# A change to a kernel

A Trainium2 kernel in raw Bass. Each change is traced through the code before it is run; then its result is given, and at the end why.

## The inputs

From the reference program:

~~~python
D_MODEL = 1024
BATCH = 1
SEQ = 512
DEPTH = 1
LRU_HEADS = 8
LRU_BLOCK = D_MODEL // 8
D_LRU = LRU_HEADS * LRU_BLOCK
CONV_GROUPS = 4
D_CONV = CONV_GROUPS * (D_MODEL // 8)
D_MIX = D_LRU + D_CONV
D_IN = 2 * D_LRU + 3 * D_CONV
IN_SPLITS = (D_LRU, 2 * D_LRU, 2 * D_LRU + D_CONV, 2 * D_LRU + 2 * D_CONV)
LRU_CONV_W = 4
LRU_PADS = ((LRU_CONV_W - 1, 0), (0, LRU_CONV_W - 1))
LRU_C = 8.0
SHORT_CONV_W = 3
PEER_HEADS = 8
PEER_QDIM = 256
PEER_HALF = PEER_QDIM // 2
N_KEYS = 128
N_EXPERTS = N_KEYS * N_KEYS
PEER_TOPK = 16
PEER_CHUNK = 128
LN_EPS = 1e-5
RMS_EPS = 1e-6
ALPHA = (2.0 * DEPTH) ** 0.25
BETA = (8.0 * DEPTH) ** -0.25
kernel_name = "hymba_griffin_shortconv_peer_encoder_block"
_drawn_inputs = setup_inputs
def setup_inputs(seed: int = 0) -> dict:
    key = jax.random.key(seed)
    ks = jax.random.split(key, 28)
    f32 = jnp.float32
    L = DEPTH
    def nrm(k, shape, scale):
        return jax.random.normal(k, shape, f32) * scale
    a0 = jax.random.uniform(ks[10], (L, 2, D_LRU), f32, minval=0.9, maxval=0.999)
    p = a0 ** (1.0 / LRU_C)
    lam = jnp.log(p) - jnp.log1p(-p)
    return {
        "x": nrm(ks[0], (BATCH, SEQ, D_MODEL), 1.0),
        "ln_emb_g": 1.0 + nrm(ks[1], (D_MODEL,), 0.02),
        "ln_emb_b": nrm(ks[2], (D_MODEL,), 0.02),
        "w_in": nrm(ks[3], (L, D_MODEL, D_IN), D_MODEL ** -0.5),
        "lru_conv_w": nrm(ks[4], (L, 2, LRU_CONV_W, D_LRU), LRU_CONV_W ** -0.5),
        "lru_conv_b": nrm(ks[5], (L, 2, D_LRU), 0.01),
        "lru_wa": nrm(ks[6], (L, 2, LRU_HEADS, LRU_BLOCK, LRU_BLOCK), LRU_BLOCK ** -0.5),
        "lru_ba": nrm(ks[7], (L, 2, D_LRU), 0.01),
        "lru_wx": nrm(ks[8], (L, 2, LRU_HEADS, LRU_BLOCK, LRU_BLOCK), LRU_BLOCK ** -0.5),
        "lru_bx": nrm(ks[9], (L, 2, D_LRU), 0.01),
        "lru_lambda": lam,
        "conv_w": nrm(ks[11], (L, SHORT_CONV_W, D_CONV), SHORT_CONV_W ** -0.5),
        "norm_lru_g": 1.0 + nrm(ks[12], (L, D_LRU), 0.02),
        "norm_conv_g": 1.0 + nrm(ks[13], (L, D_CONV), 0.02),
        "w_out": nrm(ks[14], (L, D_MIX, D_MODEL), BETA * D_MIX ** -0.5),
        "ln1_g": 1.0 + nrm(ks[15], (L, D_MODEL), 0.02),
        "ln1_b": nrm(ks[16], (L, D_MODEL), 0.02),
        "peer_wq": nrm(ks[17], (L, D_MODEL, PEER_HEADS * PEER_QDIM), D_MODEL ** -0.5),
        "peer_k1": nrm(ks[18], (L, N_KEYS, PEER_HALF), PEER_HALF ** -0.5),
        "peer_k2": nrm(ks[19], (L, N_KEYS, PEER_HALF), PEER_HALF ** -0.5),
        "peer_u": nrm(ks[20], (L, N_EXPERTS, D_MODEL), D_MODEL ** -0.5),
        "peer_v": nrm(ks[21], (L, N_EXPERTS, D_MODEL), BETA),
        "ln2_g": 1.0 + nrm(ks[22], (L, D_MODEL), 0.02),
        "ln2_b": nrm(ks[23], (L, D_MODEL), 0.02),
    }
def setup_inputs(seed=0):
    import zlib
    import numpy as np
    out = dict(_drawn_inputs(seed))
    spreads = {}
    factors = {'lru_ba': 20.279, 'lru_bx': 6.741, 'norm_conv_g': 2.694, 'ln2_g': 7.967, 'ln2_b': 8.217}
    for name, (base, spread) in spreads.items():
        noise = np.random.default_rng([zlib.crc32(name.encode()), seed]).standard_normal(out[name].shape)
        drawn = base * np.exp(spread * noise) if base else spread * noise
        out[name] = __import__('jax').numpy.asarray(drawn.astype(out[name].dtype))
    for name, factor in factors.items():
        out[name] = (out[name] * factor).astype(out[name].dtype)
    return out
~~~

## The kernel

This version passes the check below. Parts that the changes do not touch are left out, as marked.

~~~python
from contextlib import ExitStack
import numpy as np
import concourse.bass as bass
from concourse import mybir
F32 = mybir.dt.float32
F32R = mybir.dt.float32r
BF16 = mybir.dt.bfloat16
U32 = mybir.dt.uint32
I32 = mybir.dt.int32
ALU = mybir.AluOpType
ACT = mybir.ActivationFunctionType
AX = mybir.AxisListType
P = 128
T, D = 512, 1024
TB, KD = T // P, D // P
HALF_D = D // 2
HEADS = 8
CONV = 4
MIX = HEADS + CONV
# ... lines 20 to 22 left out
QH, TOPK = 8, 16
KEYS = 128
SLOTS = QH * TOPK
# ... lines 26 to 28 left out
DT = TB - 1
DTOK = DT * P
QC = 2 * QH
QUERIES_LAST = 3
FIRST = 3
EXTRA = (3, 7, 7)
BESIDE_TOKENS = 16
CLOSING = 9
BY_QUERIES = QC + QUERIES_LAST
MADE = BY_QUERIES + FIRST + sum(EXTRA) + DT * BESIDE_TOKENS + CLOSING
# ... lines 39 to 43 left out
U_FROM = sum(BESIDE) * GATE_TURNS + sum(BETWEEN)
# ... lines 45 to 47 left out
class Chain:
    def __init__(self, eng, sem):
        self.eng, self.sem, self.n = eng, sem, 0
# ... lines 51 to 54 left out
def after(eng, sem, count):
    if not isinstance(count, int) or count > 0:
        eng.wait_ge(sem, count)
def build(nc, a, out, gates_dram, act_dram):
    ctx = ExitStack()
    with ctx:
        sem = lambda name: ctx.enter_context(nc.semaphore(name))
        sb = lambda name, shape, dt=F32: ctx.enter_context(nc.sbuf_tensor(name, shape, dt))
        bank = [ctx.enter_context(nc.psum_tensor(f"bank{i}", [P, 512], F32)) for i in range(8)]
        h = sb("h", [P, TB, D])
        ident = sb("ident", [P, P])
        ones = sb("ones", [P, P])
        iota = sb("iota", [P, KEYS])
        small = sb("small", [P, 3])
        pB = sb("pB", [P, PC_END])
        mixer(nc, a, sem, bank, h, ident, ones, iota, small, pB)
        xhi = sb("xhi", [P, KD, T], F32R)
        xlo = sb("xlo", [P, KD, T], F32R)
        acts = ActPipeline(nc, a, sem, sb, bank, ident, xhi, xlo)
        far = GatherPath(nc, a, sem, sb, h[:, DT, :])
        acts.whole = far.sum[0].rearrange("p (k e) -> p k e", k=KD)
        with ExitStack() as rs:
# ... lines 77 to 86 stand in the diff
        self.gain, self.shift, self.whole, self.hi, self.lo = gain, shift, whole, hi, lo
        self.turned, self.whole_ready, self.hi_ready, self.ready = (sem(f"{name}_{n}") for n in (
            "turned", "whole_ready", "hi_ready", "split"))
    def turn(self, eng, tb, k):
        ins = self.nc.tensor.transpose(self.bank[k][:, tb * P:(tb + 1) * P], self.h[:, tb, k * P:(k + 1) * P],
                                       self.ident[:, :])
        if tb == TB - 1:
            ins.then_inc(self.turned, 1)
    def shape(self, eng, k):
        eng.wait_ge(self.turned, k + 1)
        after(eng, self.ready, k - 1)
# ... lines 98 to 105 left out
def mixer(nc, a, sem, bank, h, ident, ones, iota, small, pB):
    V, S, G = nc.vector, nc.scalar, nc.gpsimd
    with ExitStack() as st:
        sb = lambda name, shape, dt=F32: st.enter_context(nc.sbuf_tensor(name, shape, dt))
# ... lines 110 to 116 left out
        wo = sb("wo", [P, MIX, D])
        y = sb("y", [P, MIX, T])
        ln = sb("ln", [P, 2, D])
# ... lines 120 to 136 left out
        turner = ByChannel(nc, sem, "hT", h, bank, ident, pB[:, PC_EMB_G:PC_EMB_G + KD],
# ... lines 138 to 140 left out
        g_loaded = [sem(f"gate_weights_loaded{i}") for i in range(2)]
# ... lines 142 to 156 left out
        order = []
# ... lines 158 to 163 left out
        n_act = lambda n: sum(not b for b in by_dve[:n + 1])
        n_dve = lambda n: sum(by_dve[:n + 1])
        rows_with = lambda n: range(2 * (n - 3), 2 * (n - 3) + 2) if 3 <= n < 3 + MIX // 2 else ()
        made = list(range(HEADS, MIX)) + list(range(HEADS))
        last = slice((TB - 1) * P, T)
        out_bank = lambda tb, i, half: bank[(4, 0)[i] + 2 * (tb % 2) + half]
        with nc.Block() as block:
            @block.sync
            def _(eng):
                for tb in range(TB):
                    eng.dma_start(h[:, tb, :], a["x"][0, tb * P:(tb + 1) * P, :]).then_inc(x_loaded[tb], 16)
                for n, c in enumerate(order):
                    after(eng, w_lo_ready, n - NW + 1)
# ... lines 177 to 182 left out
            def _(eng):
# ... lines 184 to 192 left out
                G.memset(small[:, 2:3], LN_EPS).then_inc(consts_ready, 1)
# ... lines 194 to 220 left out
                for n in range(2, HX):
                    w_lower(n)
                    if n // 2 <= TB:
# ... lines 224 to 226 left out
                        else:
                            G.tensor_tensor(out=blk, in0=blk, in1=ln[:, 1, :], op=ALU.add).then_inc(h_ready, 1)
# ... lines 229 to 242 left out
            def _(eng):
                rows = lambda r0, n, src: eng.dma_start(prow[r0 % P:r0 % P + n, r0 // P, :], src).then_inc(p_loaded, 16)
# ... lines 245 to 256 left out
                for i, name in enumerate(("ln_emb_g", "ln_emb_b")):
                    eng.dma_start(ln[:, i, :], a[name].partition_broadcast(P)).then_inc(ln_loaded, 16)
                def load_gate_weights(g):
                    for i, name in enumerate(("lru_wa", "lru_wx")):
                        eng.dma_start(wg[:, g % 2, i, :, :], a[name][0, :, g].rearrange("d i j -> i d j")
                                      ).then_inc(g_loaded[g % 2], 16)
                def w_upper(n):
                    if n < len(order):
                        eng.wait_ge(w_loaded[n % NW], 16 * (n // NW + 1))
                        S.activation(w_hi[n % 2][:, :, :], wbuf[n % NW][:, :, :], ACT.Copy).then_inc(w_hi_ready, 1)
# ... lines 267 to 273 left out
                S.activation(pA[:, :], bank[6][:, last], ACT.Copy).then_inc(p_ready, 1)
# ... lines 275 to 278 left out
                S.activation(t16[:, 2, :], t16[:, 1, :], ACT.Exp, scale=-1.0).then_inc(exp_lam, 1)
                def squares(i):
                    eng.wait_ge(y_ready, i + 1)
                    after(eng, sums_done, i - 1)
                    S.activation(sq[:, i % 2, :], y[:, made[i], :], ACT.Square).then_inc(sq_ready, 1)
                def roots(g):
                    for d in range(2):
                        eng.wait_ge(q_ready, 2 * g + d + 1)
                        S.activation(dq[:, d, :], dq[:, d, :], ACT.Sqrt, scale=0.25).then_inc(root_ready, 1)
# ... lines 288 to 291 left out
                for j in range(CONV):
                    for i in range(3):
# ... lines 294 to 296 left out
                        if i == 0:
                            after(eng, y_ready, j)
                            S.activation(dw[:, 0, :], bank[n % 2][:, :], ACT.Copy).then_inc(z_used_act, 1)
# ... lines 300 to 304 left out
                def head_input(g):
# ... lines 306 to 309 left out
                    S.activation(xp[:, g % 2, PAD:PAD + T], bank[n % 2][:, :], ACT.Copy).then_inc(z_used_act, 1)
                head_input(0)
                eng.wait_ge(sp_ready, 1)
                for g in range(HEADS):
# ... lines 314 to 316 left out
                    S.activation(y[:, g, :], bank[n % 2][:, :], ACT.Gelu_apprx_tanh).then_inc(z_used_act, 1)
                    if g + 1 < HEADS:
                        head_input(g + 1)
                    for d in range(2):
# ... lines 321 to 330 left out
                        S.activation(th[:, d, 0, :], da[:, d, :], ACT.Square).then_inc(factors_ready, 1)
# ... lines 332 to 335 left out
            def _(eng):
# ... lines 337 to 457 left out
            def _(eng):
                mm = nc.tensor.matmul
                eng.wait_ge(consts_ready, 1)
                for tb in range(TB):
                    if tb == TB - 1:
                        eng.wait_ge(p_loaded, 12 * 16)
                        nc.tensor.transpose(bank[6][:, last], prow[:, 0, :], ident[:, :])
                        nc.tensor.transpose(bank[7][:, last][:, 0:PC_END], prow[0:PC_END, 1, :],
                                            ident[0:PC_END, 0:PC_END]).then_inc(pT_ready, 1)
# ... lines 467 to 487 left out
                def head_gates(g):
                    eng.wait_ge(g_loaded[g % 2], 32 * (g // 2 + 1))
# ... lines 490 to 539 left out
class ActPipeline:
    UB = 4
    def __init__(self, nc, a, sem, sb, bank, ident, xhi, xlo):
        self.nc, self.bank, self.ident, self.xhi, self.xlo = nc, bank, ident, xhi, xlo
        self.rows = a["peer_u"][0]
        self.raw = [sb(f"u_raw{i}", [P, D]) for i in range(self.UB)]
        self.hi = [sb(f"ut_hi{i}", [P, KD, P], F32R) for i in range(2)]
        self.lo = [sb(f"ut_lo{i}", [P, KD, P], F32R) for i in range(2)]
        self.gel = sb("gel", [P, 2, DTOK])
        self.loaded = [sem(f"u_loaded{i}") for i in range(self.UB)]
        self.turned, self.hi_ready, self.lo_ready = sem("u_transposed"), sem("ut_hi_ready"), sem("ut_lo_ready")
        self.done, self.ready = sem("act_done"), sem("gelu_ready")
        self.stored = [sem(f"act_stored{i}") for i in range(2)]
    def load(self, eng, m, r):
        at = slice(m * P, (m + 1) * P) if isinstance(m, int) else bass.ds(m * P, P)
        eng.dma_start(self.raw[r % self.UB][:, :], self.rows[at, :]).then_inc(self.loaded[r % self.UB], 16)
# ... lines 556 to 558 left out
    def store(self, eng, m, r, act_dram):
        eng.wait_ge(self.ready, m + 1)
        at = slice(m * P, (m + 1) * P) if isinstance(m, int) else bass.ds(m * P, P)
        eng.dma_start(act_dram[at, :], self.gel[:, r % 2, :]).then_inc(self.stored[r % 2], 16)
# ... lines 563 to 575 left out
    def product(self, eng, m, r, b=2, spare=1):
# ... lines 577 to 579 left out
        for k in range(KD):
            for u, x in ((self.hi, self.xhi), (self.hi, self.xlo), (self.lo, self.xhi)):
                ins = self.nc.tensor.matmul(self.bank[b + (r % 2) * spare][:, 0:DTOK], u[r % 2][:, k, :], x[:, k, 0:DTOK],
# ... lines 583 to 588 left out
    def upper_half(self, eng, half, m, r, b, whole=None):
        if half == 0:
            after(eng, self.done, m - 1)
        eng.wait_ge(self.turned, 2 * m + half + 1)
        at = (slice(None), slice(4 * half, 4 * half + 4), slice(None))
        turned = self.bank[b].rearrange("p (k e) -> p k e", k=4)
        ins = self.nc.scalar.activation(self.hi[r % 2][at], turned, ACT.Copy)
        if whole is not None:
            after(eng, self.lo_ready, 2 * m + half - 1)
            ins = self.nc.scalar.activation(whole[:, 4 * half:4 * half + 4, :], turned, ACT.Copy)
        ins.then_inc(self.hi_ready, 1)
    def gelu(self, eng, m, r, b=None):
        eng.wait_ge(self.done, m + 1)
        self.nc.scalar.activation(self.gel[:, r % 2, :], self.bank[2 + r % 2 if b is None else b][:, 0:DTOK],
                                  ACT.Gelu).then_inc(self.ready, 1)
    def gelu_to_store(self, eng, m, r, stores):
        after(eng, self.stored[r % 2], 16 * stores)
        self.gelu(eng, m, r)
    def lower(self, eng, m, r):
        for half in range(2):
            at = (slice(None), slice(4 * half, 4 * half + 4), slice(None))
# ... lines 610 to 618 left out
    def lower_half(self, eng, half, m, r, b):
        at = (slice(None), slice(4 * half, 4 * half + 4), slice(None))
# ... lines 621 to 623 left out
class GatherPath:
    FROM = 3
    def __init__(self, nc, a, sem, sb, x):
        self.nc, self.x = nc, x
        self.tables = (a["peer_u"][0], a["peer_v"][0])
        self.tile = [sb(f"gathered{i}", [P, D]) for i in range(RING)]
        self.index = [sb(f"row_index{i}", [P, 1], I32) for i in range(RING)]
        self.rows = sb("expert_rows", [P, SLOTS], I32)
        self.gate = sb("expert_gates", [P, SLOTS])
        self.act = sb("expert_acts", [P, SLOTS])
        self.gel = sb("expert_gelus", [P, SLOTS])
        self.product = sb("gather_product", [P, D])
        self.sum = [sb(f"gather_sum{i}", [P, D]) for i in range(2)]
        self.listed, self.index_ready = sem("rows_listed"), sem("row_index_ready")
        self.loaded = [sem(f"tile_gathered{i}") for i in range(RING)]
        self.used, self.gelu_ready, self.weights_ready = sem("tile_used"), sem("gather_gelu"), sem("gather_weights")
    def start(self, eng, kind, q, j):
        nc, r = self.nc, j % RING
        k = q - kind * SLOTS
        if not (isinstance(q, int) and q < RING):
            eng.wait_ge(self.used, q + (self.FROM + 1 - RING))
        nc.gpsimd.tensor_copy(self.index[r][:, :], self.rows[:, bass.ds(k, 1)]).then_inc(self.index_ready, 1)
        eng.wait_ge(self.index_ready, 2 * q + 1)
        eng.sem_inc(self.index_ready, 1)
        nc.gpsimd.indirect_dma_start(out=self.tile[r][:, :], out_offset=None, in_=self.tables[kind],
                                     in_offset=bass.IndirectOffsetOnAxis(ap=self.index[r][:, 0:1], axis=0),
                                     ).then_inc(self.loaded[r], 16)
    def use(self, eng, kind, q, j, loads):
# ... lines 652 to 655 left out
        if kind == 0:
            ins = V.scalar_tensor_tensor(out=self.product[:, :], in0=self.tile[r][:, :], scalar=1.0, in1=self.x,
                                         op0=ALU.mult, op1=ALU.mult, accum_out=self.act[:, bass.ds(k, 1)])
        else:
            y = self.sum[j % 2][:, :]
            ins = V.scalar_tensor_tensor(out=y, in0=self.tile[r][:, :], scalar=self.gate[:, bass.ds(k, 1)], in1=y,
                                         op0=ALU.mult, op1=ALU.add)
        ins.then_inc(self.used, 1)
    def weigh(self, eng):
        V = self.nc.vector
        eng.wait_ge(self.gelu_ready, 1)
        V.tensor_tensor(out=self.gate[:, :], in0=self.gate[:, :], in1=self.gel[:, :], op=ALU.mult)
        for y in self.sum:
            ins = V.memset(y[:, :], 0.0)
        ins.then_inc(self.weights_ready, 1)
        eng.wait_ge(self.weights_ready, 1)
# ... lines 672 to 677 stand in the diff
    with ExitStack() as st:
        sb = lambda name, shape, dt=F32: st.enter_context(nc.sbuf_tensor(name, shape, dt))
        NW = 3
        wq = [sb(f"wq{i}", [P, KD, P]) for i in range(NW)]
        wq_hi = [sb(f"wq_hi{i}", [P, KD, P], F32R) for i in range(2)]
        wq_lo = [sb(f"wq_lo{i}", [P, KD, P], F32R) for i in range(2)]
        keys = sb("keys", [P, 2, P])
        keysT = sb("keysT", [P, 2, P])
        qT = sb("qT", [P, 2, T])
        rep = sb("rep", [P, TB, KEYS])
        best = sb("best", [P, 2, TB, TOPK])
        cand = sb("cand", [P, TB, TOPK, TOPK])
        crep = sb("crep", [P, TB, TOPK * TOPK])
        ln = sb("ln1", [P, 2, D])
        turner = ByChannel(nc, sem, "x", h, bank[4:] + bank[:4], ident, pB[:, PC_LN1_G:PC_LN1_G + KD],
# ... lines 693 to 699 left out
        with nc.Block() as block:
            @block.sync
            def _(eng):
                def load_wq(n):
                    after(eng, wq_lo_ready, n - NW + 1)
# ... lines 705 to 711 left out
                for i, name in enumerate(("ln1_g", "ln1_b")):
                    eng.dma_start(ln[:, i, :], a[name][0].partition_broadcast(P)).then_inc(ln_loaded, 16)
                for m in range(UB):
                    acts.load(eng, m, m)
                for n in range(QC):
# ... lines 717 to 719 left out
                    acts.store(eng, n, n, act_dram)
                for m in range(QC, BY_QUERIES):
                    acts.load_ahead(eng, m, m)
                    acts.store(eng, m, m, act_dram)
            @block.scalar
            def _(eng):
                def wq_upper(n):
                    eng.wait_ge(wq_loaded[n % NW], 16 * (n // NW + 1))
                    after(eng, q_done, n - 1)
                    S.activation(wq_hi[n % 2][:, :, :], wq[n % NW][:, :, :], ACT.Copy).then_inc(wq_hi_ready, 1)
# ... lines 730 to 734 left out
                S.activation(keysT[:, :, :], bank[6][:, 0:2 * P].rearrange("p (s k) -> p s k", s=2),
                             ACT.Copy).then_inc(kt_ready, 1)
                acts.upper(eng, 0, 0)
                for n in range(QC):
                    eng.wait_ge(q_done, n + 1)
                    after(eng, s_done, n - 1)
                    S.activation(qT[:, n % 2, :], bank[4 + n % 2][:, :], ACT.Copy).then_inc(qT_ready, 1)
# ... lines 742 to 749 left out
            def _(eng):
                link = Chain(eng, pool_chain)
                for n in range(QC):
# ... lines 753 to 760 left out
                    if 0 < n <= TB:
                        blk = h[:, n - 1, :]
                        link(G.tensor_tensor(out=blk, in0=blk, in1=ln[:, 0, :], op=ALU.mult))
                        link(G.tensor_tensor(out=blk, in0=blk, in1=ln[:, 1, :], op=ALU.add))
# ... lines 765 to 767 left out
            def _(eng):
# ... lines 769 to 772 left out
                def scores(n):
# ... lines 774 to 776 left out
                    after(eng, s_used, n - 1)
# ... lines 778 to 781 left out
                for n in range(QC):
                    eng.wait_ge(wq_lo_ready, n + 1)
                    after(eng, qT_ready, n - 1)
# ... lines 785 to 793 left out
                    if n == 0:
                        eng.wait_ge(keys_loaded, 32)
                        tr(bank[6][:, 0:P], keys[:, 0, :], ident[:, :])
                        tr(bank[6][:, P:2 * P], keys[:, 1, :], ident[:, :]).then_inc(kt_done, 1)
# ... lines 798 to 805 left out
            def _(eng):
# ... lines 807 to 823 left out
                for n in range(QC):
                    q, side = n // 2, n % 2
                    eng.wait_ge(s_done, n + 1)
                    top16(lambda tb: bank[6 + n % 2][:, tb * P:(tb + 1) * P], lambda tb: rep[:, tb, :],
                          lambda tb: best[:, side, tb, :], lambda tb: key[:, tb, q, side, :]).then_inc(s_used, 1)
                    if side == 1:
                        shape = [P, TB, TOPK, TOPK]
                        eng.wait_ge(s_used, n + 1)
                        link(V.tensor_tensor(out=cand[:, :, :, :], in0=best[:, 0, :, :].unsqueeze(3).broadcast_to(shape),
# ... lines 833 to 839 stand in the diff
    LOOPS = P // (2 * NT * PER)
    assert LOOPS == GATE_TURNS and LOOPS * PER == BESIDE_TOKENS
    STEPS = P // NT
    PARTS = 7
    assert min(EXTRA[1:] + (CLOSING,)) >= PARTS - 1
    UB = acts.UB
    extra = lambda tb: EXTRA[tb] if tb >= 0 else FIRST
# ... lines 847 to 853 stand in the diff
        iotab = sb("iotab", [P, TOPK], BF16)
        hit = sb("hit", [P, QH, TOPK, TOPK], BF16)
        sel = sb("sel", [P, 3, SLOTS])
        ex = sb("ex", [P, QH, TOPK])
        total = sb("total", [P, QH])
        selT = sb("selT", [P, 3, P])
        first = sb("first", [P, 2, NT, KEYS])
# ... lines 861 to 868 stand in the diff
        def gathers_beside(tb, j):
            each, at = BESIDE[tb] // PER, sum(BESIDE[:tb]) * LOOPS + sum(BETWEEN[:tb + 1])
            return range(at + j * each, at + (j + 1) * each)
        def beside(eng, tb, step):
            base = first_of(tb)
            for j in range(extra(tb)):
                step(base + j, base + j, None, None)
            if tb < 0:
                return
            with eng.Fori(0, LOOPS) as it:
                for j in range(PER):
                    step(base + extra(tb) + it * PER + j, base + extra(tb) + j, it, j)
            if tb == DT - 1:
                for m in range(MADE - CLOSING, MADE):
                    step(m, m, None, None)
        with nc.Block() as block:
            @block.vector
            def _(eng):
                link = Chain(eng, chain)
                link(V.tensor_copy(iotab[:, :], iota[:, 0:TOPK]))
                heads = [P, QH, TOPK]
                flat = hit[:, :, :, :].rearrange("p q k j -> p (q k) j")
                shape = [P, SLOTS, TOPK]
                def places(tb):
                    V.tensor_tensor(out=ex[:, :, :], in0=top[:, tb, :, :], in1=top[:, tb, :, 0:1].broadcast_to(heads),
                                    op=ALU.subtract).then_inc(less_max, 1)
                    p_in = pos[:, tb, :, :].rearrange("p q k -> p (q k)")
                    V.tensor_scalar(out=place[:, 0, :], in0=p_in, scalar1=4, scalar2=None, op0=ALU.logical_shift_right)
                    V.tensor_scalar(out=place[:, 1, :], in0=p_in, scalar1=TOPK - 1, scalar2=None, op0=ALU.bitwise_and)
                    link(V.tensor_copy(keyf[:, :, :, :], key[:, tb, :, :, :]))
# ... lines 899 to 902 left out
                def choose(tb, side):
                    link(V.tensor_tensor(out=hit[:, :, :, :], in0=hit[:, :, :, :],
                                         in1=keyf[:, :, side, :].unsqueeze(2).broadcast_to([P, QH, TOPK, TOPK]),
                                         op=ALU.mult))
                    if tb < DT and side == 0:
                        after(eng, selT_done, tb)
                    link(V.tensor_reduce(sel[:, side, :], flat, AX.X, ALU.add))
                def softmax(tb):
                    eng.wait_ge(exp_ready, 1 if tb == DT else tb + 2)
                    link(V.tensor_reduce(total[:, :], ex[:, :, :], AX.X, ALU.add))
                    link(V.reciprocal(total[:, :], total[:, :]))
                    dst = far.gate[:, :] if tb == DT else sel[:, 2, :]
                    ins = V.tensor_tensor(out=dst.rearrange("p (q k) -> p q k", q=QH), in0=ex[:, :, :],
                                          in1=total[:, :].unsqueeze(2).broadcast_to(heads), op=ALU.mult)
                    if tb == DT:
                        link(V.scalar_tensor_tensor(out=far.rows[:, :], in0=sel[:, 0, :], scalar=float(KEYS),
                                                    in1=sel[:, 1, :], op0=ALU.mult, op1=ALU.add))
                        V.sem_inc(far.listed, 1)
                        V.sem_inc(far.used, far.FROM)
                    else:
                        ins.then_inc(sel_ready, 1)
                def select(tb, part):
                    if part == 0:
                        places(tb)
                        match(0)
                    elif part == 1:
                        choose(tb, 0)
                    elif part == 2:
                        match(1)
                        choose(tb, 1)
                    elif part == 3:
                        softmax(tb)
                for tb in range(-1, DT):
                    block_of_rows = DT if tb < 0 else tb
                    select(block_of_rows, 0)
                    def step(m, r, it, j):
                        if it is None:
                            part = m - first_of(tb) + 1
                            if part == extra(tb):
                                for rest in range(part, 4):
                                    select(block_of_rows, rest)
                            elif part < extra(tb):
                                select(block_of_rows, part)
                            acts.lower_pair(eng, m + 1, r + 1)
                            for q in gathers_between(tb, part - 1):
                                far.use(eng, 0, q, q, q // RING + 1)
# ... lines 949 to 951 left out
                        for u in range(2):
                            n = tb * STEPS + it * (2 * PER) + (2 * j + u)
                            t = it * (2 * PER * NT) + (2 * j + u) * NT
                            eng.wait_ge(g_done, n + 1)
                            shape = [P, NT, KEYS]
                            V.tensor_tensor(out=second[:, u, :, :], in0=iota[:, :].unsqueeze(1).broadcast_to(shape),
                                            in1=selT[:, 1, bass.ds(t, NT)].unsqueeze(2).broadcast_to(shape),
                                            op=ALU.is_equal)
                            for q in range(NT):
                                ins = V.tensor_scalar(out=first[:, u, q, :], in0=iota[:, :],
                                                      scalar1=selT[:, 0, bass.ds(t + q, 1)],
                                                      scalar2=selT[:, 2, bass.ds(t + q, 1)], op0=ALU.is_equal, op1=ALU.mult)
                            ins.then_inc(hot_ready, 1)
                        acts.lower_pair(eng, m + 1, r + 1)
                        for q in gathers_beside(tb, j):
                            far.use(eng, 0, it * BESIDE[tb] + q, q, it * (BESIDE[tb] // RING) + q // RING + 1)
                    beside(eng, tb, step)
            @block.gpsimd
            def _(eng):
                for tb in range(-1, DT):
                    def step(m, r, it, j):
                        if it is None and m == MADE - CLOSING:
                            for q in range(U_FROM + AHEAD, U_FROM + RING):
                                far.start(eng, 0, q, q)
                        if it is None:
                            for q in gathers_between(tb, m - first_of(tb)):
                                far.start(eng, 0, q + AHEAD, q + AHEAD)
                        else:
                            for q in gathers_beside(tb, j):
                                far.start(eng, 0, it * BESIDE[tb] + (q + AHEAD), q + AHEAD)
                    beside(eng, tb, step)
                    if tb < 0:
                        eng.wait_ge(far.listed, 1)
                        for q in range(AHEAD):
                            far.start(eng, 0, q, q)
            @block.scalar
            def _(eng):
                eng.sem_inc(g_copied, 2)
                for tb in range(-1, DT):
                    eng.wait_ge(less_max, tb + 2)
                    S.activation(ex[:, :, :], ex[:, :, :], ACT.Exp).then_inc(exp_ready, 1)
                    def step(m, r, it, j):
                        base = first_of(tb) + extra(tb)
                        if it is None:
                            stores = m // 2
                        else:
                            stores = it * (PER // 2) + (base + j) // 2
                        acts.upper_pair(eng, m + 1, r + 1)
                        if it is None and tb >= 0 and m == base - 1:
                            eng.wait_ge(selT_done, tb + 1)
# ... lines 1002 to 1015 stand in the diff
            @block.tensor
            def _(eng):
                eng.sem_inc(g_done, 2)
                for tb in range(-1, DT):
                    def step(m, r, it, j):
                        base = first_of(tb) + extra(tb)
                        acts.turn(eng, m + 1, r + 1, (m + 1) // UB + 1 if it is None else it + (r + 1) // UB + 1)
                        acts.product(eng, m, r)
                        if it is None and tb >= 0 and m == base - 1:
                            eng.wait_ge(sel_ready, tb + 1)
                            after(eng, selT_ready, tb)
                            for i in range(3):
                                ins = nc.tensor.transpose(bank[6][:, i * P:(i + 1) * P], sel[:, i, :], ident[:, :])
                            ins.then_inc(selT_done, 1)
                        if it is None:
                            return
                        for u in range(2):
                            n = tb * STEPS + it * (2 * PER) + (2 * j + u)
                            eng.wait_ge(hot_ready, n + 1)
                            eng.wait_ge(g_copied, n + 1)
                            for q in range(NT):
                                ins = nc.tensor.matmul(bank[4 + u][:, q * KEYS:(q + 1) * KEYS], second[:, u, q, :],
                                                       first[:, u, q, :], start=True, stop=True)
                            ins.then_inc(g_done, 1)
                    beside(eng, tb, step)
            @block.sync
            def _(eng):
                def store_gates(tb, i):
                    if i == 0:
# ... lines 1045 to 1052 stand in the diff
                            store_gates(DT - 1, m - (MADE - CLOSING))
# ... lines 1054 to 1067 stand in the diff
    STEPS = KEYS
    GATHERS = 2 * TURN
    u_turns = (SLOTS - U_FROM) // GATHERS
    v_turns = TURNS - u_turns
    tail_tiles = SLOTS - v_turns * GATHERS
    assert TURNS * SLOT == KEYS - MADE and GATHERS % RING == 0 and 2 < u_turns < TURNS - 1
# ... lines 1074 to 1090 stand in the diff
        w_hi = [sb(f"w_hi{i}", [P, DTOK], F32R) for i in range(SLOT)]
        w_lo = [sb(f"w_lo{i}", [P, DTOK], F32R) for i in range(SLOT)]
        ln = sb("ln2", [P, 2, D])
        bn = sb("bn2", [P, TB, 2, 6])
# ... lines 1095 to 1103 stand in the diff
        ln2_loaded, var_ready, rstd_ready, norm_ready, stored = (sem(n) for n in (
            "ln2_loaded", "var2_ready", "rstd2_ready", "norm2_ready", "out_stored"))
        y_ready, left_ready, right_ready = sem("y_block_ready"), sem("out_left_ready"), sem("out_right_ready")
        chain, pool_chain = sem("dve_chain_experts"), sem("pool_chain_experts")
        def steps(eng, step, between=lambda: None):
            def turn(t, kind, then):
                def tiles(i):
                    for j in range(2 * i, 2 * i + 2):
                        yield (kind if i < TURN else then, t * GATHERS + (U_FROM + j), j,
                               t * (GATHERS // RING) + (U_FROM + j) // RING + 1)
                for i in range(TURN):
                    step(t * TURN + i, i, t, tiles)
# ... lines 1116 to 1119 left out
            between()
            with eng.Fori(u_turns, TURNS - 1) as t:
                turn(t, 1, 1)
            turn(TURNS - 1, 1, None)
            for n in range(TAIL, STEPS):
                q = q_of(n)
                step(n, n % TURN, None, lambda i: [(1, q, q, q // RING + 1)] if q < 2 * SLOTS else [])
        def affine(eng, engine, link, at, cols, ready):
            blk = h[:, LAST[at], cols]
# ... lines 1129 to 1153 stand in the diff
                    if static and n + SLOT >= STEPS:
                        ahead = None
                    elif static:
                        ahead = block_of(n + SLOT)
                    else:
                        ahead = t * SLOT + (i // 2 + 2 + (MADE if live else 0))
                    if live and not (static and MADE + t * SLOT + i // 2 + acts.UB >= KEYS):
# ... lines 1161 to 1176 stand in the diff
                        eng.wait_ge(ready, at + 1)
                        eng.dma_start(out[0, tb * P:(tb + 1) * P, cols], h[:, tb, cols]).then_inc(stored, 16)
                eng.wait_ge(stored, 2 * 16 * TB)
            @block.tensor
            def _(eng):
                mm = nc.tensor.matmul
                def outputs(n, i):
                    first, last = (isinstance(n, int) and n == e for e in (0, STEPS - 1))
                    r = i % SLOT
                    eng.wait_ge(v_lo_ready, n + 1)
                    eng.wait_ge(w_lo_ready, n + 1)
                    for tb in range(DT):
# ... lines 1189 to 1197 left out
                def step(n, i, t, tiles):
                    if is_live(n, i):
                        m, r = t * SLOT + (MADE + i // 2), MADE + i // 2
                        more = not (isinstance(m, int) and m + 1 == KEYS)
# ... lines 1202 to 1206 left out
                    if not (isinstance(n, int) and n == 0):
# ... lines 1208 to 1211 left out
            def _(eng):
                def v_upper(n, i, t_loads):
                    r = i % SLOT
                    eng.wait_ge(v_loaded[r], 16 * t_loads)
                    if not (isinstance(n, int) and n < SLOT):
                        eng.wait_ge(y_done, n - SLOT + 1)
                    S.activation(v_hi[r][:, :], v_raw[r][:, :], ACT.Copy).then_inc(v_hi_ready, 1)
                def step(n, i, t, tiles):
                    live = is_live(n, i)
                    m, r = (t * SLOT + (MADE + i // 2), MADE + i // 2) if live else (0, 0)
                    more = live and not (isinstance(m, int) and m + 1 == KEYS)
                    if more:
                        acts.upper_half(eng, 0, m + 1, r + 1, 0)
                    if not (isinstance(n, int) and n + 2 >= STEPS):
                        loads = (n + 2) // SLOT + 1 if isinstance(n, int) else t * (TURN // SLOT) + (i + 2) // SLOT + 1
                        v_upper(n + 2, i + 2, loads)
                    if live:
                        if isinstance(n, int) and n < 4:
                            eng.wait_ge(acts.stored[r % 2], 16 * (MADE // 2))
# ... lines 1231 to 1234 left out
                    S.activation(w_hi[i % SLOT][:, :], w32[:, i % 2, :], ACT.Copy).then_inc(w_hi_ready, 1)
# ... lines 1236 to 1239 left out
                steps(eng, step, between=lambda: far.gelu(eng))
                for at, tb in enumerate(LAST):
                    eng.wait_ge(rstd_ready, at + 1)
                    S.activation(h[:, tb, :], h[:, tb, :], ACT.Identity, scale=rs[:, tb, :],
                                 bias=shift[:, tb, :]).then_inc(norm_ready, 1)
            @block.gpsimd
            def _(eng):
                def start(tiles):
                    for kind, q, j, _ in tiles:
                        if not (isinstance(q, int) and q < U_FROM + RING):
                            far.start(eng, kind, q, j)
                def step(n, i, t, tiles):
                    if t is None:
                        ahead = q_of(n) + 2
                        for q in range(q_of(n) if n == TAIL else ahead, min(ahead + 1, 2 * SLOTS)):
                            far.start(eng, 1, q, q)
                    elif not (isinstance(n, int) and n + 1 == TAIL):
                        start(tiles(i + 1))
                steps(eng, step)
                eng.wait_ge(far.index_ready, 2 * 2 * SLOTS)
                link = Chain(eng, pool_chain)
                eng.wait_ge(ln2_loaded, 32)
# ... lines 1262 to 1273 left out
            def _(eng):
# ... lines 1275 to 1279 left out
                def step(n, i, t, tiles):
# ... lines 1281 to 1290 left out
                    else:
                        k = i // 2 if t is not None else block_of(n)
                        loads = block_of(n) // 2 + 1 if isinstance(n, int) else t * (SLOT // 2) + k // 2 + 1
                        eng.wait_ge(a_loaded[k % 2], 16 * loads)
                        act = a_in[k % 2][:, :]
                    loads = n // SLOT + 1 if isinstance(n, int) else t * (TURN // SLOT) + i // SLOT + 1
                    eng.wait_ge(g_loaded[i % SLOT], 16 * loads)
# ... lines 1298 to 1310 left out
                eng.wait_ge(ln2_loaded, 32)
# ... lines 1312 to 1333 left out
def kernel(**inputs):
# ... lines 1335 to 1343 left out
    gates_dram = nc.dram_tensor("gate_matrix", (KEYS, KEYS, DTOK), F32, kind="Internal").ap()
    act_dram = nc.dram_tensor("activations", (MADE * P, DTOK), F32, kind="Internal").ap()
# ... lines 1346 to 1348 left out
~~~

## The check

Each version is built for the chip and then run in the instruction-level simulator with its race detector on. The run must end, and the outputs must be finite and agree with the reference within bounds. A version can fail by a data race, a semaphore race, a deadlock, NaN or inf, wrong values, a read of memory that it has not written, or a refusal by the build. The simulator fills memory that was never written with NaN and refuses most reads of bytes that still belong to an earlier tile. The race detector takes semaphore waits and drains, with what follows from them, as order. Queue order serves between TensorE's matmuls and transposes, except in the row-tile case below; on another engine it does not order a compute instruction's write after an earlier compute instruction's read, whatever the distance. It also counts as data races, when nothing orders them, two engines on one PSUM bank and 32-partition quadrant, reads included; two matmuls from different row tiles of one tiling mode into one bank and quadrant; and two Pool instructions in which different Q7 cores both read or both write the same 16 partitions, the cores being counted from each operand's start partition. A wait on an engine's compute instruction covers its earlier compute instructions. Most reads of SBUF or PSUM bytes last written under another tensor's name are refused, padding included.

## Change 1, to the kernel above

~~~diff
--- before.py
+++ after.py
@@ -77,10 +77,12 @@
             rb = lambda name, shape, dt=F32: rs.enter_context(nc.sbuf_tensor(name, shape, dt))
             top = rb("top", [P, TB, QH, TOPK])
             pos = rb("pos", [P, TB, QH, TOPK], U32)
-            key = rb("key", [P, TB, QH, 2, TOPK], U32)
+            key = far.sum[1].bitcast(U32).rearrange("p (b q s k) -> p b q s k", b=TB, q=QH, s=2)
             queries(nc, a, sem, bank, h, ident, pB, xhi, xlo, acts, act_dram, top, pos, key)
-            gates(nc, sem, bank, ident, iota, acts, far, act_dram, top, pos, key, gates_dram)
-        experts(nc, a, sem, bank, h, small, acts, far, act_dram, gates_dram, out)
+            shared = rb("gate_rows_then_feed", [P, ExpertFeed.GATE_ROWS, P])
+            feed = ExpertFeed(a, sem, shared.rearrange("p i t -> p (i t)"), act_dram, gates_dram)
+            gates(nc, sem, bank, ident, iota, acts, far, act_dram, top, pos, key, gates_dram, shared, feed)
+            experts(nc, a, sem, bank, h, small, acts, far, act_dram, feed, out)
 class ByChannel:
     def __init__(self, nc, sem, name, h, bank, ident, gain, shift, whole, hi, lo):
         self.nc, self.h, self.bank, self.ident = nc, h, bank, ident
@@ -672,6 +674,42 @@
     def gelu(self, eng):
         eng.wait_ge(self.used, SLOTS + self.FROM)
         self.nc.scalar.activation(self.gel[:, :], self.act[:, :], ACT.Gelu).then_inc(self.gelu_ready, 1)
+class ExpertFeed:
+    SLOT = 4
+    GATE_ROWS = 54
+    def __init__(self, a, sem, shared, act_dram, gates_dram):
+        self.v_rows, self.act_dram = a["peer_v"][0], act_dram
+        self.g_rows = gates_dram.rearrange("i j t -> (i j) t")
+        at = 0
+        def part(columns):
+            nonlocal at
+            at += columns
+            return shared[:, at - columns:at]
+        self.v_raw = [part(D) for _ in range(self.SLOT)]
+        self.g_in = [part(DTOK) for _ in range(self.SLOT)]
+        self.a_in = [part(DTOK) for _ in range(2)]
+        assert at <= self.GATE_ROWS * P
+        self.v_loaded = [sem(f"v_loaded{i}") for i in range(self.SLOT)]
+        self.g_loaded = [sem(f"g_loaded{i}") for i in range(self.SLOT)]
+        self.a_loaded = [sem(f"a_loaded{i}") for i in range(2)]
+    def rows(self, b):
+        return slice(b * P, (b + 1) * P) if isinstance(b, int) else bass.ds(b * P, P)
+    def load_v(self, eng, i, b):
+        r = i % self.SLOT
+        eng.dma_start(self.v_raw[r], self.v_rows[self.rows(b), :]).then_inc(self.v_loaded[r], 16)
+    def load_g(self, eng, i, b):
+        r = i % self.SLOT
+        eng.dma_start(self.g_in[r], self.g_rows[self.rows(b), :]).then_inc(self.g_loaded[r], 16)
+    def load_a(self, eng, i, b):
+        eng.dma_start(self.a_in[i % 2], self.act_dram[self.rows(b), :]).then_inc(self.a_loaded[i % 2], 16)
+    def block_of(self, n):
+        return n // 2 + (MADE if n % 2 == 1 else 0)
+    def load_first(self, eng):
+        for n in range(self.SLOT):
+            self.load_v(eng, n, self.block_of(n))
+            self.load_g(eng, n, self.block_of(n))
+            if n % 2 == 0:
+                self.load_a(eng, n // 2, n // 2)
 def queries(nc, a, sem, bank, h, ident, pB, xhi, xlo, acts, act_dram, top, pos, key):
     V, S, G = nc.vector, nc.scalar, nc.gpsimd
     UB = acts.UB
@@ -833,7 +871,7 @@
                                              in1=best[:, 1, :, :].unsqueeze(2).broadcast_to(shape), op=ALU.add))
                         link(top16(lambda tb: cand[:, tb, :, :].rearrange("p a b -> p (a b)"), lambda tb: crep[:, tb, :],
                                    lambda tb: top[:, tb, q, :], lambda tb: pos[:, tb, q, :]))
-def gates(nc, sem, bank, ident, iota, acts, far, act_dram, top, pos, key, gates_dram):
+def gates(nc, sem, bank, ident, iota, acts, far, act_dram, top, pos, key, gates_dram, shared, feed):
     V, S = nc.vector, nc.scalar
     NT = 4
     PER = 4
@@ -847,7 +885,10 @@
     first_of = lambda tb: BY_QUERIES + FIRST + sum(EXTRA[:tb]) + tb * BESIDE_TOKENS if tb >= 0 else BY_QUERIES
     with ExitStack() as st:
         sb = lambda name, shape, dt=F32: st.enter_context(nc.sbuf_tensor(name, shape, dt))
-        stage = sb("stage", [P, KEYS, P])
+        LOW = feed.GATE_ROWS
+        LOW_PARTS = LOW * PARTS // KEYS + 1
+        assert LOW_PARTS * KEYS // PARTS == LOW
+        stage = (shared, sb("stage", [P, KEYS - LOW, P]))
         place = sb("place", [P, 2, SLOTS], U32)
         placef = sb("placef", [P, 2, SLOTS], BF16)
         keyf = sb("keyf", [P, QH, 2, TOPK], BF16)
@@ -861,8 +902,8 @@
         second = sb("second", [P, 2, NT, KEYS])
         chain, less_max, exp_ready, sel_ready, selT_done, selT_ready = (sem(n) for n in (
             "dve_chain_gates", "less_max", "exp_ready", "sel_ready", "sel_transposed", "selT_ready"))
-        hot_ready, g_done, g_copied, g_stored = (sem(n) for n in (
-            "one_hot_ready", "g_done", "g_copied", "g_stored"))
+        hot_ready, g_done, g_copied = (sem(n) for n in ("one_hot_ready", "g_done", "g_copied"))
+        g_stored = [sem("g_low_stored"), sem("g_high_stored")]
         def gathers_between(tb, k):
             at = sum(BESIDE[:tb]) * LOOPS + sum(BETWEEN[:tb]) + 2 * (k - 3)
             return range(at, at + 2) if tb >= 0 and BETWEEN[tb] and 3 <= k < 3 + BETWEEN[tb] // 2 else ()
@@ -1002,14 +1043,16 @@
                             after(eng, hot_ready, tb * STEPS)
                             S.activation(selT[:, :, :], bank[6][:, 0:3 * P].rearrange("p (a t) -> p a t", a=3),
                                          ACT.Copy).then_inc(selT_ready, 1)
-                            after(eng, g_stored, 16 * PARTS * tb)
+                            after(eng, g_stored[0], 16 * LOW_PARTS * tb)
+                            after(eng, g_stored[1], 16 * (PARTS - LOW_PARTS) * tb)
                         if it is not None:
                             for u in range(2):
                                 n = tb * STEPS + it * (2 * PER) + (2 * j + u)
                                 t = it * (2 * PER * NT) + (2 * j + u) * NT
                                 eng.wait_ge(g_done, n + 3)
-                                S.activation(stage[:, :, bass.ds(t, NT)],
-                                             bank[4 + u].rearrange("p (t i) -> p i t", t=NT),
+                                made = bank[4 + u].rearrange("p (t i) -> p i t", t=NT)
+                                S.activation(stage[0][:, :, bass.ds(t, NT)], made[:, 0:LOW, :], ACT.Copy)
+                                S.activation(stage[1][:, :, bass.ds(t, NT)], made[:, LOW:KEYS, :],
                                              ACT.Copy).then_inc(g_copied, 1)
                         acts.gelu_to_store(eng, m, r, stores)
                     beside(eng, tb, step)
@@ -1045,8 +1088,10 @@
                         eng.wait_ge(g_copied, (tb + 1) * STEPS + 2)
                     for part in (0, 1) if i == 0 else (i + 1,) if i + 1 < PARTS else ():
                         at = slice(part * KEYS // PARTS, (part + 1) * KEYS // PARTS)
+                        high = int(part >= LOW_PARTS)
+                        kept = slice(at.start - high * LOW, at.stop - high * LOW)
                         eng.dma_start(gates_dram[at, :, tb * P:(tb + 1) * P].rearrange("i j t -> j i t"),
-                                      stage[:, at, :]).then_inc(g_stored, 16)
+                                      stage[high][:, kept, :]).then_inc(g_stored[high], 16)
                 for tb in range(-1, DT):
                     def step(m, r, it, j):
                         if it is None and m >= MADE - CLOSING:
@@ -1054,14 +1099,15 @@
                         elif it is None and tb > 0:
                             store_gates(tb - 1, m - first_of(tb))
                         acts.load_ahead(eng, m, r)
+                        if it is None and m == MADE - 3:
+                            eng.wait_ge(g_stored[0], 16 * LOW_PARTS * DT)
+                            feed.load_first(eng)
                         acts.store(eng, m, r, act_dram)
                     beside(eng, tb, step)
-                eng.wait_ge(g_stored, 16 * PARTS * DT)
-                for i in range(2):
-                    eng.wait_ge(acts.stored[i], 16 * (MADE // 2))
-def experts(nc, a, sem, bank, h, small, acts, far, act_dram, gates_dram, out):
+                eng.wait_ge(g_stored[1], 16 * (PARTS - LOW_PARTS) * DT)
+def experts(nc, a, sem, bank, h, small, acts, far, act_dram, feed, out):
     V, S, G = nc.vector, nc.scalar, nc.gpsimd
-    SLOT = 4
+    SLOT = feed.SLOT
     TURN = 2 * SLOT
     TURNS = (KEYS - MADE) // SLOT
     TAIL = TURNS * TURN
@@ -1074,17 +1120,15 @@
     assert u_turns * GATHERS == SLOTS - U_FROM and 0 <= tail_tiles <= STEPS - TAIL
     LAST = (DT, *range(DT))
     LEFT, RIGHT = slice(0, 6 * P), slice(6 * P, D)
-    is_live = lambda n, i: i % 2 == 0 and (not isinstance(n, int) or n < TAIL)
+    is_live = lambda n, i: i % 2 == 1 and (not isinstance(n, int) or n < TAIL)
     q_of = lambda n: 2 * SLOTS - tail_tiles + n - TAIL
     def block_of(n):
         if n >= TAIL:
             return n - TURNS * SLOT
-        return n // TURN * SLOT + n % TURN // 2 + (MADE if n % 2 == 0 else 0)
+        return feed.block_of(n)
     with ExitStack() as st:
         sb = lambda name, shape, dt=F32: st.enter_context(nc.sbuf_tensor(name, shape, dt))
-        v_raw = [sb(f"v_raw{i}", [P, D]) for i in range(SLOT)]
-        g_in = [sb(f"g_in{i}", [P, DTOK]) for i in range(SLOT)]
-        a_in = [sb(f"a_in{i}", [P, DTOK]) for i in range(2)]
+        v_raw, g_in, a_in = feed.v_raw, feed.g_in, feed.a_in
         v_hi = [sb(f"v_hi{i}", [P, D], F32R) for i in range(SLOT)]
         v_lo = [sb(f"v_lo{i}", [P, D], F32R) for i in range(SLOT)]
         w32 = sb("w32", [P, 2, DTOK])
@@ -1095,9 +1139,7 @@
         mv = sb("mv2", [P, TB, 2])
         rs = sb("rs2", [P, TB, 1])
         shift = sb("shift2", [P, TB, 1])
-        v_loaded = [sem(f"v_loaded{i}") for i in range(SLOT)]
-        g_loaded = [sem(f"g_loaded{i}") for i in range(SLOT)]
-        a_loaded = [sem(f"a_loaded{i}") for i in range(2)]
+        v_loaded, g_loaded, a_loaded = feed.v_loaded, feed.g_loaded, feed.a_loaded
         w_made, w_hi_ready, w_lo_ready, v_hi_ready, v_lo_ready = (sem(n) for n in (
             "w_made", "w_hi_ready", "w_lo_ready", "v_hi_ready", "v_lo_ready"))
         y_done = sem("y_step_done")
@@ -1129,25 +1171,11 @@
             eng.wait_ge(norm_ready, at + 1)
             link(engine.tensor_tensor(out=blk, in0=blk, in1=ln[:, 0, cols], op=ALU.mult))
             engine.tensor_tensor(out=blk, in0=blk, in1=ln[:, 1, cols], op=ALU.add).then_inc(ready, 1)
-        v_rows = a["peer_v"][0]
-        g_rows = gates_dram.rearrange("i j t -> (i j) t")
-        rows = lambda b: slice(b * P, (b + 1) * P) if isinstance(b, int) else bass.ds(b * P, P)
         with nc.Block() as block:
             @block.sync
             def _(eng):
-                def load_v(i, b):
-                    eng.dma_start(v_raw[i % SLOT][:, :], v_rows[rows(b), :]).then_inc(v_loaded[i % SLOT], 16)
-                def load_g(i, b):
-                    eng.dma_start(g_in[i % SLOT][:, :], g_rows[rows(b), :]).then_inc(g_loaded[i % SLOT], 16)
-                def load_a(i, b):
-                    eng.dma_start(a_in[i % 2][:, :], act_dram[rows(b), :]).then_inc(a_loaded[i % 2], 16)
-                for n in range(SLOT):
-                    load_v(n, block_of(n))
-                    load_g(n, block_of(n))
-                for k in range(2):
-                    load_a(k, k)
-                eng.dma_start(ln[:, 0, :], a["ln2_g"][0].partition_broadcast(P)).then_inc(ln2_loaded, 16)
-                eng.dma_start(ln[:, 1, :], a["ln2_b"][0].partition_broadcast(P)).then_inc(ln2_loaded, 16)
+                for i in range(2):
+                    eng.wait_ge(acts.stored[i], 16 * (MADE // 2))
                 def step(n, i, t, tiles):
                     live = is_live(n, i)
                     static = isinstance(n, int)
@@ -1161,16 +1189,19 @@
                         acts.load_ahead(eng, t * SLOT + (MADE + i // 2), MADE + i // 2)
                     if ahead is not None:
                         eng.wait_ge(v_lo_ready, n + 1)
-                        load_v(i, ahead)
+                        feed.load_v(eng, i, ahead)
                     eng.wait_ge(w_made, n + 1)
                     if ahead is not None:
-                        load_g(i, ahead)
+                        feed.load_g(eng, i, ahead)
                     if not live:
                         k = i // 2 if not (static and n >= TAIL) else block_of(n)
                         if static and block_of(n) + 2 < MADE:
-                            load_a(k, block_of(n) + 2)
+                            feed.load_a(eng, k, block_of(n) + 2)
                         elif not static:
-                            load_a(k, t * SLOT + i // 2 + 2)
+                            feed.load_a(eng, k, t * SLOT + i // 2 + 2)
+                    if static and n == TAIL:
+                        eng.dma_start(ln[:, 0, :], a["ln2_g"][0].partition_broadcast(P)).then_inc(ln2_loaded, 16)
+                        eng.dma_start(ln[:, 1, :], a["ln2_b"][0].partition_broadcast(P)).then_inc(ln2_loaded, 16)
                 steps(eng, step)
                 for at, tb in enumerate(LAST):
                     for cols, ready in ((RIGHT, right_ready), (LEFT, left_ready)):
~~~

### Trace

1. Hunks in order.
- build: `key` becomes a U32 view of `far.sum[1]`; `shared` [P,54,P] and `feed` are made; `gates` and `experts` share that scope.
- `ExpertFeed`: carves `v_raw`, `g_in`, `a_in` from `shared`; owns `v_loaded`, `g_loaded`, `a_loaded`; `load_first` loads four steps.
- gates signature; `stage` becomes a pair (rows 0:54 in `shared`, 54:128 new); `g_stored` becomes two semaphores.
- Scalar: waits on both `g_stored`, and two activations per bank.
- Sync stores: choice of half and semaphore.
- Sync steps: at `m == MADE - 3`, a wait on `g_stored[0]`, then `feed.load_first`; the final wait covers `g_stored[1]` only; the `acts.stored` waits leave.
- experts: `SLOT` from feed, parity of `is_live` and `block_of` flipped, buffers from feed, `acts.stored` waits at its start, ln2 loads moved to `n == TAIL`.

2. `key` as a view. Columns: TB*QH*2*TOPK = 4*8*2*16 = 1024 = D, both 4-byte types, so the view is exact and stays under one tensor name. Who else writes `sum[1]`? `weigh` memsets it and `use` with kind 1 writes it. The printed gathers in gates use kind 0, which writes `product` and `act`. `weigh` waits for `gelu_ready`, which comes from `far.gelu` in the expert phase. `acts.whole` is `sum[0]`, a different tensor. No overlap in time is visible.

3. Space in `shared`. 4*1024 + 4*384 + 2*384 = 6400 columns; 54*128 = 6912. It fits. Whole-phase space: the old gates phase held 65536 for stage, 17984 for its other printed tiles and 8192 for top, pos, key: 91712 bytes above the common part. New experts: v_hi and v_lo 32768, w32 3072, w_hi and w_lo 12288, ln 8192, small statistics 256, shared 27648, top and pos 4096: 88320. That is below what already fitted.

4. Partition of the stage. `LOW_PARTS` = 54*7//128 + 1 = 2 + 1 = 3, and 3*128//7 = 54, so the assertion holds. Parts: 0:18, 18:36, 36:54, 54:73, 73:91, 91:109, 109:128. For part 3, `kept` is 0:19; for part 6 it is 55:74, the last 74 rows. The views match in length.

5. Scalar copies. For u = 0, the first activation reads `made[:, 0:54, :]` and writes `stage[0]`; the second carries `g_copied`. Both are on ScalarE and a wait on the second covers the first. The reuse waits for tb = 1 are 16*3*1 = 48 and 16*4*1 = 64, every store of block 0. For tb = 2 they are 96 and 128. Both halves are protected.

6. When the first feed loads issue. BY_QUERIES = 19, MADE = 19 + 3 + 17 + 48 + 9 = 96. Closing steps are m = 87..95, with i = m - 87. `store_gates(2, i)`: i = 0 stores parts 0 and 1 (m = 87), i = 1 part 2 (m = 88), i = 2 part 3, i = 3 part 4 (m = 90), i = 4 part 5 (m = 91), i = 5 part 6 (m = 92). At m = 93 the wait is `g_stored[0]` >= 16*3*3 = 144, exactly nine low stores. Overwriting the SBUF bytes of `shared` is therefore ordered after the low stores have read them.

7. Which DRAM rows do those loads read? `block_of(n)` = n//2 plus MADE for odd n: n = 0 gives 0, n = 1 gives 96, n = 2 gives 1, n = 3 gives 97. `load_g(eng, n, self.block_of(n))` reads `g_rows[b*P:(b+1)*P, :]`, which is `gates_dram[b, :, :]` over all 384 token columns. Blocks 0 and 1 are in part 0, covered by `g_stored[0]`. Blocks 96 and 97 are in part 5 (91:109), stored from `stage[1]` and counted on `g_stored[1]`.

8. Is there another wait that orders the part 5 store of tb = 2 before `load_g` of 96 and 97? ScalarE's last wait on `g_stored[1]` is `16 * (PARTS - LOW_PARTS) * tb` = 128 at tb = 2, covering blocks 0 and 1 of tokens only. Sync waits for `16 * 4 * DT` = 192 only after `beside` for the last tb, after m = 95. The store of part 5 issues at m = 91; the load at m = 93.

9. Could the activation stores supply the order indirectly? Before m = 93, sync ran `acts.store(92)`, which waits `ready` >= 93. `gelu(92)` first waited `stored[0]` >= 16*46, meaning store 90 has landed. Store 90 issued before the part 5 store at m = 91, so even reading it as covering earlier DMAs would leave part 5 out. `load_ahead` lines are left out, but the last tile load that sync's waits cover by m = 93 is that of tile 93, issued at m = 89, before the part 5 store. Queue order does not help: the Trainium skill's DMA page states that two DMAs through one queue are not ordered and that a DMA reading what an earlier one wrote needs a wait on the first one's completion semaphore. So `gates_dram[96]` and `[97]`, columns 256:384, are written and read with nothing between them.

10. The act rows. `load_a` reads `act_dram` blocks 0 and 1. Stores 0 and 1 landed before `gelu(2)` and `gelu(3)`, and sync has waited `ready` past them. That read is closed by `eng.wait_ge(self.ready, m + 1)`.

11. Moved `acts.stored` waits. They open the experts sync body, 16*48 on each parity, ahead of any later `load_a`, so blocks up to 95 are safe. ScalarE's own wait for n < 4 still meets live n = 1 and 3, with r = 96 and 97, one of each parity.

12. Expert order. n = 0 is non-live with block 0, n = 1 live with block 96. Dynamic `ahead` for odd i is t*4 + i//2 + 2 + 96, the same-parity block of n + 4. For n = 62, block 31 is followed by `load_a(1, 33)`; for n = 64, block 32 loads 34 into slot 0. The slots and counts agree. The ln2 loads at n = 64 precede the printed `ln2_loaded` waits of 32, met by two increments of 16. No cycle appears in the printed lines; some vector and tensor bodies are left out.

13. Ranking. The first fault met is the unguarded read of `gates_dram` rows 96 and 97 in `load_first` at m = 93, against part 5's store at m = 91. It exists on every schedule, since no wait on `g_stored[1]` stands between. Values may well come out right in time order, but the race detector should report it. The forecast is a data race in DRAM.

Verdict before the run: it fails with a data race (chance of passing: 5 in 100).

### Result

The version failed with a data race.

~~~text
RaceCondition: Single-core race (core 0)
READ(gate_matrix) without proper synchronization with prior op WRITE(gate_matrix) that updates g_high_stored to 176, but this READ only waited on g_high_stored >= 160. Both are SDMA packets (numbered per (queue, engine) ring, over the whole run, in the order their producers registered them): prior is packets on HWDGE queue of SP (qSPDynamicHW) engines 0,1,2,3,4,5,6,7,8,9,10,11,12,13,14,15 (#269 on engine 0); current is packets on HWDGE queue of SP (qSPDynamicHW) engines 0,1,2,3,4,5,6,7,8,9,10,11,12,13,14,15 (#280 on engine 0): same ring (engine 0), but no packet from #269 up to (not including) [cut]
Prior Instruction I-10432 :  SP DMACopy out=[dt.float32@gate_matrix_set+4473088:[[384, 128], [49152, 18], [1, 128]]] in=[dt.float32@stage_set+4736:[[9472, 128], [128, 18], [1, 128]]] queue=qSPDynamicHW mode=Copy oob_is_err=True cce_op=AluOpType.bypass single_packet=False ant_dge_precooked=True  update:S[g_high_stored]+=16
Current Instruction I-10449 :  SP DMACopy out=[dt.float32@gate_rows_then_feed_set+4480:[[6912, 128], [1, 384]]] in=[dt.float32@gate_matrix_set+4718592:[[384, 128], [1, 384]]] queue=qSPDynamicHW mode=Copy oob_is_err=True cce_op=AluOpType.bypass single_packet=False ant_dge_precooked=True  update:S[g_loaded1]+=16
~~~

## Trying a fix

Steps 7 to 9 found this: I-10449 loads block 96 from `gate_matrix`, while I-10432 stores part 5, raising `g_high_stored` to 176; only 160 was waited for. The repair needs the full 192, since part 6's increments could fill a wait for 176. Block 97 is cured too.

~~~diff
--- before.py
+++ after.py
@@ -1102,4 +1102,5 @@
                         if it is None and m == MADE - 3:
                             eng.wait_ge(g_stored[0], 16 * LOW_PARTS * DT)
+                            eng.wait_ge(g_stored[1], 16 * (PARTS - LOW_PARTS) * DT)
                             feed.load_first(eng)
                         acts.store(eng, m, r, act_dram)
~~~

At `m == MADE - 3` all twelve high stores have been issued, the last at m = 92, so the wait for 192 can end without later work and orders parts 5 and 6 before `load_first`. Space and counts stay unchanged, and the final wait merely repeats. The remaining risk is the flipped order of live steps in the expert phase, which the first fault hid and whose bodies are partly left out. Chance of passing: 85 in 100.

The patched version passed the check.

The run confirms that the full wait for the high stores removes the race, and its end bears out the order of live steps in the simulator; the patched version was not run on a chip. The patch cures the fault and keeps the early loads inside the gates phase. It gives up some overlap: `load_v`, `load_a` and the gate loads of blocks 0 and 1 now also wait for parts 5 and 6, which they do not read. The final wait on `g_stored[1]` could go.

## Why change 1 failed

The deciding rule is on the Trainium skill's DMA page: a DMA that reads what an earlier one wrote must wait for its completion semaphore. Before the change, `eng.wait_ge(g_stored, 16 * PARTS * DT)` stood after the last `beside` in the gates sync body, ahead of the two `acts.stored` waits, and every `load_g` came later, in the expert phase. Change 1 moved the first four `load_g` calls ahead of the full wait for the high stores, so on a chip the loads of blocks 96 and 97 could read stale gates; this was not run on a chip.

The trace in hindsight. The forecast was right, by the real cause. Steps 7 to 9 decided it, and they hold: blocks 96 and 97 lie in part 5, the strongest printed wait on `g_stored[1]` before the load is 128, and an earlier act store cannot cover part 5. The 160 in the message likely follows from act store 90, issued after part 4 and waited for before `gelu(92)`.

Step 4 is false in "the last 74 rows": 55:74 is the last 19 of 74. Step 12 is false in "`load_a(1, 33)`": at n = 62, i is 6, so k = 3 and the call is `load_a(3, 33)` in the trace's shorthand, which lands in slot 3 % 2 = 1.

Step 10's claim about `gelu(2)` rests partly on left-out lines of the queries phase. Step 12's finding of no cycle had unseen vector and tensor bodies; the pass of the patched version settles those doubts for the simulator.

To carry over. When one completion semaphore is split in two and loads are moved ahead of the final wait, map every row each early load reads to the store and semaphore that cover it; a wait that frees the SBUF space does not order the DRAM rows of stores that are counted on the other semaphore and issued after those it waits for.
